# Odd mixer: the gate half and the retention values are projected in 512-column row products, with weights loaded by contraction block and one shared value tile

A Trainium2 kernel in Tile, reviewed for correctness before it was run.

## The reference

~~~python
import math
import jax, jax.numpy as jnp
from jax import lax
import numpy as np
D_MODEL = 1024
BATCH = 1
SEQ = 1024
DEPTH = 2
CHUNK = 64
Q_BLOCK = 128
HEAD_DIM = 64
A_HEADS = 4
A_VDIM = 2 * HEAD_DIM
B_HEADS = 8
B_LEFT_CHUNKS = 8
REL_CLIP = 128
C_HEADS = 4
C_QK_DIM = 64
C_V_DIM = 128
D_CHUNK = 128
D_GROUPS = 4
D_WIDTH = 512
D_FF = -(-(8 * D_MODEL) // (3 * 256)) * 256
A_W = A_HEADS * A_VDIM
B_W = B_HEADS * HEAD_DIM
C_W = C_HEADS * C_V_DIM
C_QK_W = C_HEADS * C_QK_DIM
IN_EVEN = 3 * A_W + 3 * B_W
IN_ODD = 2 * C_QK_W + 2 * C_W + 2 * D_WIDTH
MIX_EVEN = A_W + B_W
MIX_ODD = C_W + D_WIDTH
N_EVEN = (DEPTH + 1) // 2
N_ODD = DEPTH // 2
ALPHA = (2.0 * DEPTH) ** 0.25
BETA = (8.0 * DEPTH) ** -0.25
LN_EPS = 1e-5
NEG_INF = -1e30
kernel_name = 'hybrid_streaming_diffattn_band_retnet_sgu'
def layer_norm(x, g, b):
    xf = x.astype(jnp.float32)
    mu = jnp.mean(xf, -1, keepdims=True)
    var = jnp.mean(jnp.square(xf - mu), -1, keepdims=True)
    return ((xf - mu) * lax.rsqrt(var + LN_EPS)).astype(x.dtype) * g + b
def rms_norm(x, g):
    xf = x.astype(jnp.float32)
    return (xf * lax.rsqrt(jnp.mean(xf * xf, -1, keepdims=True) + LN_EPS)).astype(x.dtype) * g
def group_norm_heads(x, g, b):
    xf = x.astype(jnp.float32)
    mu = jnp.mean(xf, -1, keepdims=True)
    var = jnp.mean(jnp.square(xf - mu), -1, keepdims=True)
    y = ((xf - mu) * lax.rsqrt(var + LN_EPS)).astype(x.dtype)
    return y.reshape(x.shape[0], x.shape[1], -1) * g + b
def alibi_slopes(n_heads):
    return 2.0 ** (-8.0 * jnp.arange(1, n_heads + 1, dtype=jnp.float32) / n_heads)
def diff_attention(q, k, v, lam, lam_init, subln_g):
    bsz, seq, h, _, d = q.shape
    nb = seq // Q_BLOCK
    kpos = jnp.arange(seq)
    slopes = alibi_slopes(h)
    scale = d ** -0.5
    def one_block(args):
        qb, i = args
        tq = i * Q_BLOCK + jnp.arange(Q_BLOCK)
        s = jnp.einsum('bqhmd,bkhmd->bhmqk', qb, k).astype(jnp.float32) * scale
        dist = jnp.abs(tq[:, None] - kpos[None, :]).astype(jnp.float32)
        allowed = (kpos[None, :] // CHUNK) <= (tq[:, None] // CHUNK)
        bias = jnp.where(allowed[None], -slopes[:, None, None] * dist[None], NEG_INF)
        p = jax.nn.softmax(s + bias[None, :, None], axis=-1)
        w = (p[:, :, 0] - lam * p[:, :, 1]).astype(v.dtype)
        return jnp.einsum('bhqk,bkhe->bqhe', w, v)
    qbs = q.reshape(bsz, nb, Q_BLOCK, h, 2, d).swapaxes(0, 1)
    o = lax.map(one_block, (qbs, jnp.arange(nb)))
    o = o.swapaxes(0, 1).reshape(bsz, seq, h, 2 * d)
    o = rms_norm(o, subln_g) * (1.0 - lam_init)
    return o.reshape(bsz, seq, h * 2 * d)
def band_attention(q, k, v, rel_bias):
    bsz, seq, h, d = q.shape
    nc = seq // CHUNK
    nband = B_LEFT_CHUNKS + 1
    pad = B_LEFT_CHUNKS * CHUNK
    band = nband * CHUNK
    rel = pad + jnp.arange(CHUNK)[:, None] - jnp.arange(band)[None, :]
    bias = rel_bias.astype(jnp.float32)[:, jnp.clip(rel, -REL_CLIP, REL_CLIP) + REL_CLIP]
    key_pos = (jnp.arange(nc)[:, None] - B_LEFT_CHUNKS) * CHUNK + jnp.arange(band)[None, :]
    valid = key_pos >= 0
    scale = d ** -0.5
    def one_seq(args):
        qs, ks, vs = args
        qc = qs.reshape(nc, CHUNK, h, d)
        kp = jnp.pad(ks, ((pad, 0), (0, 0), (0, 0))).reshape(nc + B_LEFT_CHUNKS, CHUNK, h, d)
        vp = jnp.pad(vs, ((pad, 0), (0, 0), (0, 0))).reshape(nc + B_LEFT_CHUNKS, CHUNK, h, d)
        kb = jnp.concatenate([kp[j:j + nc] for j in range(nband)], axis=1)
        vb = jnp.concatenate([vp[j:j + nc] for j in range(nband)], axis=1)
        s = jnp.einsum('cqhd,ckhd->hcqk', qc, kb).astype(jnp.float32) * scale + bias[:, None]
        s = jnp.where(valid[None, :, None, :], s, NEG_INF)
        p = jax.nn.softmax(s, axis=-1).astype(vs.dtype)
        return jnp.einsum('hcqk,ckhd->cqhd', p, vb).reshape(seq, h * d)
    return lax.map(one_seq, (q, k, v))
def retention(q, k, v):
    bsz, seq, h, dk = q.shape
    dv = v.shape[-1]
    nc = seq // CHUNK
    log_gamma = jnp.log(1.0 - 2.0 ** (-5.0 - jnp.arange(h, dtype=jnp.float32)))
    idx = jnp.arange(CHUNK, dtype=jnp.float32)
    diff = idx[:, None] - idx[None, :]
    decay_mask = jnp.where(diff >= 0, jnp.exp(log_gamma[:, None, None] * jnp.maximum(diff, 0.0)), 0.0)
    q_decay = jnp.exp(log_gamma[:, None] * (idx + 1.0))
    k_decay = jnp.exp(log_gamma[:, None] * (CHUNK - 1.0 - idx))
    chunk_decay = jnp.exp(log_gamma * CHUNK)
    def to_chunks(t):
        return t.astype(jnp.float32).reshape(bsz, nc, CHUNK, h, t.shape[-1]).transpose(1, 0, 3, 2, 4)
    qc, kc, vc = to_chunks(q), to_chunks(k * dk ** -0.5), to_chunks(v)
    scores = jnp.einsum('cbhld,cbhmd->cbhlm', qc, kc) * decay_mask
    inner = jnp.einsum('cbhlm,cbhme->cbhle', scores, vc)
    kv = jnp.einsum('cbhmd,hm,cbhme->cbhde', kc, k_decay, vc)
    def step(state, kv_c):
        return chunk_decay[None, :, None, None] * state + kv_c, state
    _, prev = lax.scan(step, jnp.zeros((bsz, h, dk, dv), jnp.float32), kv)
    cross = jnp.einsum('cbhld,cbhde->cbhle', qc, prev) * q_decay[:, :, None]
    o = (inner + cross).transpose(1, 0, 3, 2, 4).reshape(bsz, seq, h, dv)
    return o.astype(q.dtype)
def spatial_gating(z, w_s, b_s, ln_g, ln_b):
    bsz, seq, _ = z.shape
    u, v = jnp.split(z, 2, axis=-1)
    v = layer_norm(v, ln_g, ln_b)
    gw = D_WIDTH // D_GROUPS
    vc = v.reshape(bsz, seq // D_CHUNK, D_CHUNK, D_GROUPS, gw)
    causal = jnp.tril(jnp.ones((D_CHUNK, D_CHUNK), dtype=bool))
    ws = jnp.where(causal[None], w_s, 0)
    mixed = jnp.einsum('gts,bnsgc->bntgc', ws, vc) + b_s.T[:, :, None]
    return u * mixed.reshape(bsz, seq, D_WIDTH)
def swiglu(x, w_gate, w_up, w_down):
    return (jax.nn.silu(x @ w_gate) * (x @ w_up)) @ w_down
def setup_inputs(seed: int = 0) -> dict:
    key = jax.random.key(seed)
    ks = jax.random.split(key, 26)
    f32 = jnp.float32
    def nrm(k, shape, std):
        return jax.random.normal(k, shape, f32) * std
    ne, no = N_EVEN, N_ODD
    return {
        'x': nrm(ks[0], (BATCH, SEQ, D_MODEL), 1.0),
        'w_in_even': nrm(ks[1], (ne, D_MODEL, IN_EVEN), D_MODEL ** -0.5),
        'lam_q1': nrm(ks[2], (ne, HEAD_DIM), 0.1),
        'lam_k1': nrm(ks[3], (ne, HEAD_DIM), 0.1),
        'lam_q2': nrm(ks[4], (ne, HEAD_DIM), 0.1),
        'lam_k2': nrm(ks[5], (ne, HEAD_DIM), 0.1),
        'diff_subln_g': 1.0 + nrm(ks[6], (ne, A_VDIM), 0.02),
        'rel_bias': nrm(ks[7], (ne, B_HEADS, 2 * REL_CLIP + 1), 0.1),
        'w_out_even': nrm(ks[8], (ne, MIX_EVEN, D_MODEL), BETA * MIX_EVEN ** -0.5),
        'w_in_odd': nrm(ks[9], (no, D_MODEL, IN_ODD), D_MODEL ** -0.5),
        'ret_gn_g': 1.0 + nrm(ks[10], (no, C_W), 0.02),
        'ret_gn_b': nrm(ks[11], (no, C_W), 0.02),
        'sgu_ln_g': 1.0 + nrm(ks[12], (no, D_WIDTH), 0.02),
        'sgu_ln_b': nrm(ks[13], (no, D_WIDTH), 0.02),
        'sgu_w': nrm(ks[14], (no, D_GROUPS, D_CHUNK, D_CHUNK), D_CHUNK ** -0.5),
        'sgu_b': 1.0 + nrm(ks[15], (no, D_GROUPS, D_CHUNK), 0.02),
        'w_out_odd': nrm(ks[16], (no, MIX_ODD, D_MODEL), BETA * MIX_ODD ** -0.5),
        'ln_mix_g': 1.0 + nrm(ks[17], (DEPTH, D_MODEL), 0.02),
        'ln_mix_b': nrm(ks[18], (DEPTH, D_MODEL), 0.02),
        'ffn_w_gate': nrm(ks[19], (DEPTH, D_MODEL, D_FF), D_MODEL ** -0.5),
        'ffn_w_up': nrm(ks[20], (DEPTH, D_MODEL, D_FF), D_MODEL ** -0.5),
        'ffn_w_down': nrm(ks[21], (DEPTH, D_FF, D_MODEL), BETA * D_FF ** -0.5),
        'ln_ffn_g': 1.0 + nrm(ks[22], (DEPTH, D_MODEL), 0.02),
        'ln_ffn_b': nrm(ks[23], (DEPTH, D_MODEL), 0.02),
    }
def reference(x, w_in_even, lam_q1, lam_k1, lam_q2, lam_k2, diff_subln_g, rel_bias, w_out_even,
              w_in_odd, ret_gn_g, ret_gn_b, sgu_ln_g, sgu_ln_b, sgu_w, sgu_b, w_out_odd,
              ln_mix_g, ln_mix_b, ffn_w_gate, ffn_w_up, ffn_w_down, ln_ffn_g, ln_ffn_b):
    bsz, seq, _ = x.shape
    for l in range(DEPTH):
        j = l // 2
        if l % 2 == 0:
            hproj = x @ w_in_even[j]
            qa, ka, va, qb, kb, vb = jnp.split(
                hproj, [A_W, 2 * A_W, 3 * A_W, 3 * A_W + B_W, 3 * A_W + 2 * B_W], axis=-1)
            lam_init = 0.8 - 0.6 * math.exp(-0.3 * l)
            lam = (jnp.exp(jnp.sum(lam_q1[j].astype(jnp.float32) * lam_k1[j].astype(jnp.float32)))
                   - jnp.exp(jnp.sum(lam_q2[j].astype(jnp.float32) * lam_k2[j].astype(jnp.float32)))
                   + lam_init)
            o_a = diff_attention(qa.reshape(bsz, seq, A_HEADS, 2, HEAD_DIM),
                                 ka.reshape(bsz, seq, A_HEADS, 2, HEAD_DIM),
                                 va.reshape(bsz, seq, A_HEADS, A_VDIM),
                                 lam, lam_init, diff_subln_g[j])
            o_b = band_attention(qb.reshape(bsz, seq, B_HEADS, HEAD_DIM),
                                 kb.reshape(bsz, seq, B_HEADS, HEAD_DIM),
                                 vb.reshape(bsz, seq, B_HEADS, HEAD_DIM),
                                 rel_bias[j])
            mix = jnp.concatenate([o_a, o_b], axis=-1) @ w_out_even[j]
        else:
            hproj = x @ w_in_odd[j]
            qc, kc, vc, gc, zd = jnp.split(
                hproj, [C_QK_W, 2 * C_QK_W, 2 * C_QK_W + C_W, 2 * C_QK_W + 2 * C_W], axis=-1)
            o_c = retention(qc.reshape(bsz, seq, C_HEADS, C_QK_DIM),
                            kc.reshape(bsz, seq, C_HEADS, C_QK_DIM),
                            vc.reshape(bsz, seq, C_HEADS, C_V_DIM))
            o_c = group_norm_heads(o_c, ret_gn_g[j], ret_gn_b[j]) * jax.nn.silu(gc)
            o_d = spatial_gating(jax.nn.gelu(zd), sgu_w[j], sgu_b[j], sgu_ln_g[j], sgu_ln_b[j])
            mix = jnp.concatenate([o_c, o_d], axis=-1) @ w_out_odd[j]
        x = layer_norm(ALPHA * x + mix, ln_mix_g[l], ln_mix_b[l])
        x = layer_norm(ALPHA * x + swiglu(x, ffn_w_gate[l], ffn_w_up[l], ffn_w_down[l]),
                       ln_ffn_g[l], ln_ffn_b[l])
    return x
_first_inputs = setup_inputs
def setup_inputs(seed=0):
    import zlib
    import numpy as np
    out = dict(_first_inputs(seed))
    spreads = {}
    factors = {'lam_q2': 2.72,
     'lam_k2': 7.811,
     'diff_subln_g': 8.0,
     'rel_bias': 28.696,
     'ret_gn_g': 40.054,
     'ret_gn_b': 39.857,
     'sgu_ln_g': 56.643,
     'sgu_ln_b': 55.802,
     'sgu_b': 40.024}
    for name, (base, spread) in spreads.items():
        noise = np.random.default_rng([zlib.crc32(name.encode()), seed]).standard_normal(out[name].shape)
        drawn = base * np.exp(spread * noise) if base else spread * noise
        out[name] = __import__('jax').numpy.asarray(drawn.astype(out[name].dtype))
    for name, factor in factors.items():
        out[name] = (out[name] * factor).astype(out[name].dtype)
    return out
_narrow_inputs = setup_inputs
def setup_inputs(seed=0):
    out = dict(_narrow_inputs(seed))
    wider = {'ret_gn_g': 5.46, 'ret_gn_b': 5.45, 'sgu_ln_g': 5.69, 'sgu_ln_b': 5.67, 'sgu_b': 5.54}
    for name, times in wider.items():
        mean = out[name].mean()
        out[name] = (mean + times * (out[name] - mean)).astype(out[name].dtype)
    return out
_drawn_inputs = setup_inputs
def setup_inputs(seed=0):
    import zlib
    import numpy as np
    out = dict(_drawn_inputs(seed))
    spreads = {}
    factors = {}
    for name, (base, spread) in spreads.items():
        noise = np.random.default_rng([zlib.crc32(name.encode()), seed]).standard_normal(out[name].shape)
        drawn = base * np.exp(spread * noise) if base else spread * noise
        out[name] = __import__('jax').numpy.asarray(drawn.astype(out[name].dtype))
    for name, factor in factors.items():
        out[name] = (out[name] * factor).astype(out[name].dtype)
    return out
~~~

## The kernel before

This version passed the check below.

Parts that the change does not touch are left out, as marked.

~~~python
import math
from contextlib import ExitStack
import numpy as np
import concourse.bass as bass
import concourse.tile as tile
from concourse import mybir
from concourse.masks import make_identity
from concourse._compat import with_exitstack
F32 = mybir.dt.float32
F32R = mybir.dt.float32r
AF = mybir.ActivationFunctionType
ALU = mybir.AluOpType
PSUM = bass.MemoryType.PSUM
DRAM = bass.MemoryType.DRAM
P = 128
D = 1024
KT = D // P
SEQ = 1024
NB = SEQ // P
DEPTH = 2
D_FF = 2816
ALPHA = (2.0 * DEPTH) ** 0.25
LAM_INIT = 0.8 - 0.6 * math.exp(0.0)
EPS = 1e-5
AHEAD = 2
NEG = -1e30
PASSES = ((0, 0), (0, 1), (1, 0))
# ... lines 28 to 34 left out
):
    nc = tc.nc
    V, A, G, T, S = nc.vector, nc.scalar, nc.gpsimd, nc.tensor, nc.sync
    const = ctx.enter_context(tc.tile_pool(name="const", bufs=1))
    xpool = ctx.enter_context(tc.tile_pool(name="xpool", bufs=4))
    wpool = ctx.enter_context(tc.tile_pool(name="wpool", bufs=8))
    rpool = ctx.enter_context(tc.tile_pool(name="rpool", bufs=3))
    small = ctx.enter_context(tc.tile_pool(name="small", bufs=4))
    small.tile([P, 1], F32, tag="pad", name="pad")
    dpool = ctx.enter_context(tc.tile_pool(name="dpool", bufs=1, space=DRAM))
    mmp = ctx.enter_context(tc.tile_pool(name="mmp", bufs=2, space=PSUM))
    nhalf = const.tile([P, 8], F32, name="nhalf")
    V.memset(nhalf[:, 0:4], -0.5)
    V.memset(nhalf[:, 4:8], -0.125)
    ident = const.tile([P, P], F32, name="ident")
    make_identity(nc, ident)
    nident = const.tile([P, P], F32R, name="nident")
    V.tensor_scalar_mul(nident, ident, -1.0)
    def mm_tile(name):
        return mmp.tile([P, 512], F32, tag="mm", name=name)
# ... lines 55 to 59 left out
    def w_unit(name, base=False):
# ... lines 61 to 63 left out
        return (wpool if i < 8 else more_w[-1][0]).tile([P, 2, 512], F32R, tag="w", name=f"w_{name}")
    def raw_tile(name):
        i = turn[1] % (3 + (more_r[-1][1] if more_r else 0))
        turn[1] += 1
        return (rpool if i < 3 else more_r[-1][0]).tile([P, 1024], F32, tag="raw", name=name)
    def load_raw(view, name):
# ... lines 70 to 75 left out
        return raw
    def load_w(view, name, pick=None):
        raw = load_raw(view, name)
        r = []
# ... lines 80 to 83 left out
        return r
    def col_w(dram, c0, name):
        return load_w(dram[:, c0:c0 + P].rearrange("(k p) f -> p k f", p=P), name)
    def col2_w(dram, c0, name, pick=None):
        r = []
        for i in (0, 1):
            r += load_w(dram[512 * i:512 * i + 512, c0:c0 + 256].rearrange("(k p) f -> p k f", p=P), f"{name}_{i}", pick)
        return r
    def gemm_T(ps, w, xh):
        n = 0
        for k in range(KT):
# ... lines 95 to 98 left out
            if k < KT - 1:
                yield 0.65
    def gemm_R(ps, ws, xh, b4):
        n = 0
        for k in range(KT):
# ... lines 104 to 112 left out
    def x_tile(name, pool=None, tag="xT"):
        return (pool or xpool).tile([P, 4, 2, 512], F32R, tag=tag, name=name)
    def new_x(name):
        return [[x_tile(f"{name}_{h}{c}") for c in (0, 1)] for h in (0, 1)]
    def row_to_x(row, xt, b4, tpool, name, tag="tr", pe=False):
        ps = tpool.tile([P, 4, P], F32, tag=tag, name=f"xt_{name}")
# ... lines 119 to 128 left out
    def ln_stats(src, n, name, st=None):
        s0, st = st, small.tile([P, n, 6], F32, tag="st", name=f"st_{name}")
# ... lines 131 to 134 left out
        mv = small.tile([P, 2], F32, tag="mv", name=f"mv_{name}")
        V.bn_aggr(mv, st.rearrange("p a b -> p (a b)"))
        rstd = small.tile([P, 1], F32, tag="rstd", name=f"rstd_{name}")
# ... lines 138 to 140 left out
    def layer_norm(row, gb, n, name, act=False, st=None):
        mv, rstd = ln_stats(row, n, name, st)
        if act:
            nm = small.tile([P, 1], F32, tag="c", name=f"nm_{name}")
# ... lines 145 to 151 left out
    def load_gb(pool, g, b, n, name):
        r = []
        for i, a in enumerate((g, b)):
            t = pool.tile([P, n], F32, tag=f"gb{i}_{n}", name=f"gb{i}_{name}")
# ... lines 156 to 158 left out
    class OutProj:
        def __init__(self, dram, res, name):
            self.dram, self.res, self.name, self.y = dram, res, name, [None, None]
            self.xo, self.w = [[], []], [[], []]
            self.o_rows = dpool.tile([KT, P, SEQ], F32, name=f"o_rows_{name}")
# ... lines 164 to 198 left out
        def first(self):
# ... lines 200 to 203 left out
            self.part = [xpool.tile([P, 4, 1024], F32, tag="xT", name=f"part_{self.name}_{h}") for h in (0, 1)]
# ... lines 205 to 228 left out
    def even_mixer():
        with ExitStack() as st:
            vp = st.enter_context(tc.tile_pool(name="e_v", bufs=11))
            qp = st.enter_context(tc.tile_pool(name="e_qk", bufs=2))
            op_ = st.enter_context(tc.tile_pool(name="e_o", bufs=2))
            sp = st.enter_context(tc.tile_pool(name="e_s", bufs=2 * AHEAD + 2))
            bp = st.enter_context(tc.tile_pool(name="e_bias", bufs=2))
            tp = st.enter_context(tc.tile_pool(name="e_t", bufs=6))
            cp = st.enter_context(tc.tile_pool(name="e_c", bufs=1))
            scp = st.enter_context(tc.tile_pool(name="e_ps", bufs=3, space=PSUM))
            trp = st.enter_context(tc.tile_pool(name="e_tr", bufs=2, space=PSUM))
            pvp = st.enter_context(tc.tile_pool(name="e_pv", bufs=1, space=PSUM))
            xT = new_x("x0")
            def load_row(t):
                row = sp.tile([P, 1024], F32, tag="s", name=f"x_{t}") if t < 6 else raw_tile(f"x_{t}")
                S.dma_start(row, x[0, t * P:(t + 1) * P, :])
                return row
            def transposed_row(t, row):
                for c in (0, 1):
                    ps = scp.tile([P, 4, P], F32, tag="sc", name=f"xps_{t}_{c}")
# ... lines 249 to 267 left out
            def project(u):
                k2 = qp.tile([P, 2, SEQ], F32R, tag="k", name=f"k_{u}")
                q2 = [None, None]
                qks[u] = q2, k2
                def product(nm, h):
# ... lines 273 to 275 left out
                    if nm == "q":
                        q = q2[h] = qp.tile([P, 4, 512], F32R, tag="q", name=f"q_{u}_{h}", bufs=3)
# ... lines 278 to 286 left out
                def values(ts):
                    ws = weights("v", u)
                    vt = vts.setdefault(u // 2, [])
                    for t in ts:
                        ps = mm_tile("vps")
                        yield from gemm_R(ps[:, :256], ws, xT[t // 4], t % 4)
                        if u < 4:
                            if t % 2 == 0:
                                two = vp.tile([P, 2, 256], F32, tag="v", name=f"v_{u}_{t}")
                            vt.append(two[:, t % 2])
                            A.copy(vt[t], ps[:, :256])
                        else:
                            vt.append(vp.tile([P, 2, 256], F32R, tag="v", name=f"v_{u}_{t}"))
# ... lines 300 to 307 left out
            def begin(u):
                if u < 4:
                    bias = biases[u] = bp.tile([P, 1024], F32, tag="bias", name=f"ab_{u}")
# ... lines 311 to 313 left out
                bias = biases[u] = bp.tile([P, 2, 512], F32, tag="bias", name=f"bb_{u}")
                for m in (0, 1):
                    hd = 2 * (u - 4) + m
                    rv = tp.tile([P, 256], F32, tag="rv", name=f"rv_{hd}", bufs=1)
# ... lines 318 to 324 left out
            class Block:
# ... lines 326 to 337 left out
                def scores(self):
# ... lines 339 to 342 left out
                    self.mx = small.tile([P, 2], F32, tag="mx", name=f"mx_{self.nm}")
                    self.sm = small.tile([P, 2], F32, tag="sm", name=f"sm_{self.nm}")
                    self.s = [sp.tile([P, 1024], F32, tag="s", name=f"s_{self.nm}_{m}") for m in (0, 1)]
                    m2 = small.tile([P, 2, 2], F32, tag="m2", name=f"m2_{self.nm}")
                    q, qb = q2[i // 4], slice(i % 4 * P, i % 4 * P + P)
                    at = 0
                    for c, n in enumerate(self.cuts):
                        kb = slice(self.j0 * P + at, self.j0 * P + at + n)
                        sc = [scp.tile([P, 512], F32, tag="sc", name=f"sc_{self.nm}_{m}_{c}") for m in (0, 1)]
# ... lines 352 to 371 left out
                    self.rs = small.tile([P, 2], F32, tag="rs", name=f"rs_{self.nm}")
                    V.reciprocal(self.rs, self.sm)
                    if self.a:
                        c = small.tile([P, 1], F32, tag="c", name=f"c_{self.nm}")
# ... lines 376 to 382 left out
                def transposes(self, z):
                    g, n = self.groups[z]
                    ps = trp.tile([P, 4, P], F32, tag="tr", name=f"pt_{self.nm}_{z}")
# ... lines 386 to 390 left out
                    if not self.a:
                        hi, lo = (tp.tile([P, 4, P], F32R, tag="pt", name=f"pts_{self.nm}_{z}{b}") for b in (0, 1))
# ... lines 393 to 395 left out
                    pt = tp.tile([P, 4, P], F32, tag="pt", name=f"pts_{self.nm}_{z}")
# ... lines 397 to 401 left out
                def weighted(self, z, pt):
                    g, n = self.groups[z]
                    if z == 0:
                        self.o = pvp.tile([P, 2, P], F32, tag="pv", name=f"pv_{self.nm}")
# ... lines 406 to 414 left out
                def scale(self):
                    osb = self.osb = tp.tile([P, P], F32, tag="osb", name=f"osb_{self.nm}", bufs=2)
                    o, rs = self.o[:, 0], self.rs
                    sq = small.tile([P, 1], F32, tag="sq", name=f"sq_{self.nm}")
# ... lines 419 to 422 left out
                def dst(self):
                    if self.i % 4 == 0:
                        oTu[self.u, self.i // 4] = op_.tile([P, 512], F32, tag="oT", name=f"oT_{self.nm}")
# ... lines 426 to 430 left out
                def out(self):
                    ps = trp.tile([P, P], F32, tag="tr", name=f"ot_{self.nm}")
# ... lines 433 to 441 left out
                def values(self, last):
                    G_ = len(self.groups)
                    pts = []
                    lag = 1 if self.a else 2
                    for z in range(G_ + lag):
                        if z < G_:
                            pts.append(self.transposes(z))
                            yield self.t_p * self.groups[z][1]
                        if z == G_ // 2 and last is not None and last.a:
                            last.out()
                            yield 0.107
# ... lines 453 to 457 left out
                    else:
                        self.evacuate()
            rows = [load_row(t) for t in range(4)]
            weights("q", 0)
            rows += [load_row(t) for t in range(4, NB)]
            for t in range(4):
                transposed_row(t, rows[t])
            def projections():
                for u in range(8):
                    yield from project(u)
                yield from op.first()
            fill = projections()
            due = {5: 4, 8: 5, 11: 6, 13: 7}
            for n in range(32):
                next(fill)
                if n in due:
                    transposed_row(due[n], rows[due[n]])
            lv = tp.tile([P, 4, 64], F32, tag="rv", name="lv", bufs=1)
            for j, a in enumerate((lam_q1, lam_k1, lam_q2, lam_k2)):
                S.dma_start(lv[:, j], a[0].partition_broadcast(P))
            ld = small.tile([P, 2], F32, tag="rs", name="ld")
# ... lines 479 to 482 left out
            nlam = cp.tile([P, 1], F32, name="nlam")
            V.tensor_sub(nlam, ld[:, 1:2], ld[:, 0:1])
            V.tensor_scalar_add(nlam, nlam, -LAM_INIT)
            g8 = cp.tile([P, 1], F32, name="g8")
            S.dma_start(g8, diff_subln_g.rearrange("a p -> p a"))
            V.tensor_scalar_mul(g8, g8, 1.0 - LAM_INIT)
            blocks = [Block(u, i) for u in range(8) for i in range(NB)]
            N = len(blocks)
            S_ = N + AHEAD
# ... lines 492 to 503 left out
            def emit(gens, rate):
                nonlocal owed, done
                while gens:
                    for g in list(gens):
                        cost = next(g, None)
                        if cost is None:
                            while g in gens:
                                gens.remove(g)
# ... lines 512 to 517 left out
            for t in range(S_):
                s = blocks[t] if t < N else None
                p = blocks[t - AHEAD] if 0 <= t - AHEAD < N else None
                q = blocks[t - AHEAD - 1] if 0 <= t - AHEAD - 1 < N else None
                level = max((w - done + sum(main[t:d + 1])) / (d + 1 - t) for w, d in due if d >= t)
                rate = max(level - main[t], 0) / main[t]
# ... lines 524 to 526 left out
            op.middle()
            return op
    def odd_mixer(xT, zw0, res):
        with ExitStack() as st:
            p2 = st.enter_context(tc.tile_pool(name="o_2", bufs=2))
            cp = st.enter_context(tc.tile_pool(name="o_c", bufs=1))
            p1 = st.enter_context(tc.tile_pool(name="o_1", bufs=1))
            smp = st.enter_context(tc.tile_pool(name="o_ps", bufs=4, space=PSUM))
            trp = st.enter_context(tc.tile_pool(name="o_tr", bufs=2, space=PSUM))
            w_in = w_in_odd[0]
            op = OutProj(w_out_odd[0], res, "o")
            op_ = st.enter_context(tc.tile_pool(name="o_o", bufs=2))
            decay = cp.tile([P, 4, P], F32, name="decay")
            S.dma_start(decay, c_decay)
            qdec = cp.tile([P, 2, P], F32, name="qdec")
            S.dma_start(qdec, c_qdec)
            kdec = cp.tile([P, 4], F32, name="kdec")
            S.dma_start(kdec, c_kdec)
            gng = cp.tile([P, 4], F32, name="gng")
            S.dma_start(gng, ret_gn_g[0].rearrange("(h p) -> p h", p=P))
            gnb = cp.tile([P, 4], F32, name="gnb")
            S.dma_start(gnb, ret_gn_b[0].rearrange("(h p) -> p h", p=P))
            lngb = load_gb(cp, sgu_ln_g[0], sgu_ln_b[0], 512, "sgu")
            bsb = cp.tile([P, 4, P], F32, name="bsb")
            S.dma_start(bsb, sgu_b[0].partition_broadcast(P))
            wsr = p2.tile([P, 4, P], F32, tag="tmp", name="wsr")
            S.dma_start(wsr, sgu_w[0].rearrange("g t s -> t g s"))
            G.affine_select(out=wsr, in_=wsr, pattern=[[0, 4], [-1, P]], compare_op=ALU.is_ge, fill=0.0, base=0,
                            channel_multiplier=1)
            wsT = cp.tile([P, 4, P], F32, name="wsT")
            zv = p1.tile([P, NB, 512], F32, name="zv")
            def ws_transposed():
                ps = trp.tile([P, 4, P], F32, tag="tr", name="wsps")
                for g in range(4):
                    T.transpose(ps[:, g], wsr[:, g], ident)
                A.copy(wsT, ps)
                yield 0.44
            def gate():
                zw = [zw0, col2_w(w_in, 2304, "zv1")]
                for g in (0, 1):
                    for t in (4, 5, 6, 7, 0, 1, 2, 3):
                        ps = mm_tile("zps")
                        yield from gemm_R(ps[:, :256], zw[g], xT[t // 4], t % 4)
                        if g == 0:
                            A.copy(zv[:, t, :256], ps[:, :256])
                        else:
                            A.activation(zv[:, t, 256:], ps[:, :256], AF.Gelu_apprx_tanh)
                            A.activation(zv[:, t, :256], zv[:, t, :256], AF.Gelu_apprx_tanh)
                            layer_norm(zv[:, t], lngb, 1, f"sgu{t}")
                        yield 0.33
            def proj_T(c0, name, evac):
                w = col_w(w_in, c0, name)
                for h in (0, 1):
                    ps = mm_tile(f"{name}ps")
                    yield from gemm_T(ps, w, xT[h])
                    evac(ps, slice(h * 512, (h + 1) * 512))
                    yield 0.65
            class Retention:
                def __init__(self, p):
                    self.p = p
                def qkv(self):
                    p = self.p
                    qT = self.qT = p2.tile([P, SEQ], F32, tag="qT", name=f"oq_{p}")
                    kT = self.kT = p2.tile([P, SEQ], F32, tag="kT", name=f"ok_{p}")
                    yield from proj_T(p * P, f"oq{p}", lambda ps, sl: A.copy(qT[:, sl], ps))
                    yield from proj_T(256 + p * P, f"ok{p}", lambda ps, sl: A.copy(kT[:, sl], ps))
                    self.qd = p2.tile([P, NB, P], F32, tag="qd", name=f"qd_{p}")
                    V.tensor_mul(self.qd, qT.rearrange("p (c l) -> p c l", c=NB),
                                 qdec[:, p:p + 1, :].broadcast_to([P, NB, P]))
                    v = self.v = p2.tile([P, NB, 256], F32, tag="v", name=f"ov_{p}")
                    ws = col2_w(w_in, 512 + 256 * p, f"ov{p}")
                    for t in range(NB):
                        ps = mm_tile("ovps")
                        yield from gemm_R(ps[:, :256], ws, xT[t // 4], t % 4)
                        A.copy(v[:, t], ps[:, :256])
                        yield 0.33
                def gates(self):
                    gt = self.gt = p1.tile([P, 2, SEQ], F32, tag="gt", name=f"og_{self.p}")
                    for z in (0, 1):
                        yield from proj_T(1024 + (2 * self.p + z) * P, f"og{self.p}{z}",
                                          lambda ps, sl, z=z: A.activation(gt[:, z, sl], ps, AF.Silu))
                def states(self):
                    p = self.p
                    kr = p1.tile([P, NB, P], F32, tag="kr", name=f"kr_{p}")
                    for g in (0, 1):
                        ps = trp.tile([P, 4, P], F32, tag="tr", name=f"krps_{p}")
                        for j in range(4):
                            T.transpose(ps[:, j], self.kT[:, (4 * g + j) * P:(4 * g + j + 1) * P], ident)
                        for z in (0, 1):
                            V.tensor_scalar_mul(kr[:, 4 * g:4 * g + 4, z * 64:(z + 1) * 64], ps[:, :, z * 64:(z + 1) * 64],
                                                kdec[:, 2 * p + z:2 * p + z + 1])
                        yield 0.3
                    sts = self.sts = p1.tile([P, NB, P], F32, tag="sts", name=f"sts_{p}")
                    V.memset(sts[:, 0], 0.0)
                    for c in range(NB - 1):
                        ps = smp.tile([P, 2, P], F32, tag="sm", name=f"kv_{p}_{c}")
                        T.matmul(ps.rearrange("p a b -> p (a b)"), kr[:, c], self.v[:, c], start=True, stop=True)
                        for z in (0, 1):
                            r = slice(z * 64, (z + 1) * 64)
                            V.scalar_tensor_tensor(sts[r, c + 1], sts[r, c], (1.0 - 2.0 ** (-5.0 - (2 * p + z))) ** P,
                                                   ps[r, z], op0=ALU.mult, op1=ALU.add)
                        yield 0.3
                def scores(self, i):
                    z, c4 = i % 2, 4 * (i // 2)
                    h, r = 2 * self.p + z, slice(z * 64, (z + 1) * 64)
                    nm = f"{self.p}_{i}"
                    ps = smp.tile([P, 4, P], F32, tag="sm", name=f"rs_{nm}")
                    for e in range(4):
                        sl = slice((c4 + e) * P, (c4 + e + 1) * P)
                        T.matmul(ps[:, e], self.kT[r, sl], self.qT[r, sl], start=True, stop=True)
                    sT = self.sT[i] = p2.tile([P, 4, P], F32, tag="sT", name=f"sT_{nm}")
                    V.tensor_mul(sT, ps, decay[:, h:h + 1, :].broadcast_to([P, 4, P]))
                def values(self, i):
                    z, c4 = i % 2, 4 * (i // 2)
                    r = slice(z * 64, (z + 1) * 64)
                    nm = f"{self.p}_{i}"
                    po = smp.tile([P, 4, P], F32, tag="sm", name=f"ro_{nm}")
                    for e in range(4):
                        T.matmul(po[:, e], self.sT[i][:, e], self.v[:, c4 + e, z * P:(z + 1) * P], start=e == 0, stop=False,
                                 skip_group_check=True)
                    for e in range(4):
                        T.matmul(po[:, e], self.qd[r, c4 + e], self.sts[r, c4 + e], start=False, stop=e == 3,
                                 skip_group_check=True)
                    mv = small.tile([P, 4, 2], F32, tag="mv4", name=f"mv4_{nm}")
                    for e in range(4):
                        s6 = small.tile([P, 6], F32, tag="s6", name=f"s6_{nm}_{e}")
                        V.bn_stats(s6, po[:, e])
                        V.bn_aggr(mv[:, e], s6)
                    rstd = small.tile([P, 4], F32, tag="rstd4", name=f"rstd4_{nm}")
                    V.tensor_scalar_add(rstd, mv[:, :, 1], EPS)
                    G.tensor_tensor(rstd, rstd, nhalf[:, 0:4], op=ALU.pow)
                    orow = self.orow[i] = p2.tile([P, 4, P], F32, tag="orow", name=f"orow_{nm}")
                    for e in range(4):
                        V.tensor_scalar(orow[:, e], po[:, e], mv[:, e, 0:1], rstd[:, e:e + 1],
                                        op0=ALU.subtract, op1=ALU.mult)
                def out(self, i):
                    z, c4 = i % 2, 4 * (i // 2)
                    h = 2 * self.p + z
                    pt = trp.tile([P, 4, P], F32, tag="tr", name=f"rt_{self.p}_{i}")
                    for e in range(4):
                        T.transpose(pt[:, e], self.orow[i][:, e], ident)
                    sl = slice(c4 * P, (c4 + 4) * P)
                    dst = self.oT[z][:, sl]
                    V.tensor_scalar(dst, pt.rearrange("p a b -> p (a b)"), gng[:, h:h + 1], gnb[:, h:h + 1],
# ... lines 671 to 673 left out
                def heads(self):
                    self.sT, self.orow = {}, {}
                    yield from self.states()
                    self.oT = [op_.tile([P, SEQ], F32, tag="oT", name=f"oTr_{self.p}{z}") for z in (0, 1)]
                    for i in range(6):
# ... lines 679 to 687 left out
            def mix(g):
                uT = uTs[g] = p2.tile([P, SEQ], F32, tag="uT", name=f"uT_{g}")
                yield from proj_T(1536 + g * P, f"u{g}", lambda ps, sl: A.activation(uT[:, sl], ps, AF.Gelu_apprx_tanh))
            def mixed(g):
                oT = op_.tile([P, SEQ], F32, tag="oT", name=f"oTm_{g}")
                for h in (0, 1):
                    ps = smp.tile([P, 4, P], F32, tag="sm", name=f"mix_{g}_{h}")
                    for n in range(4):
                        T.matmul(ps[:, n], zv[:, 4 * h + n, g * P:(g + 1) * P], wsT[:, g], start=True, stop=True)
                    tmp = p2.tile([P, 4, P], F32, tag="tmp", name=f"mixs_{g}_{h}")
                    V.tensor_add(tmp, ps, bsb[:, g:g + 1, :].broadcast_to([P, 4, P]))
                    sl = slice(h * 512, (h + 1) * 512)
                    V.tensor_mul(oT[:, sl], tmp.rearrange("p a b -> p (a b)"), uTs[g][:, sl])
                    op.take(4 + g, h, oT[:, sl])
                    yield 0.85
            def weave(main, fill, rate):
                owed = 0.0
                for gen in main:
                    for cost in gen:
                        owed += cost * rate
                        while owed > 0 and fill:
                            c = next(fill[0], None)
                            if c is None:
                                fill.pop(0)
                            else:
# ... lines 713 to 715 left out
            uTs = {}
            r0, r1 = Retention(0), Retention(1)
            weave([], [gate()], 0)
            weave([ws_transposed()], [r0.qkv()], 1.0)
            weave([r0.heads()], [r0.gates(), r1.qkv()], 3.6)
            weave([r1.heads()], [r1.gates(), mix(0), mix(1)], 2.4)
            first = op.first()
            for g in range(4):
                weave([mixed(g)], [mix(g + 2)] if g < 2 else [first] if g == 3 else [], 5.0)
            op.middle()
            return op
    def rest(layer, op, ahead=None):
        NF = D_FF // P
        last = ahead is None
        mix_rows = dpool.tile([NB, P, 1024], F32, name=f"mix_rows{layer}")
        NP = NF // 2
        h_ops = dpool.tile([7, NP, P, 512], F32, name=f"h_ops{layer}")
        d_ops = dpool.tile([2, NP, P, 1024], F32, name=f"d_ops{layer}")
        scratch = None if ahead is None else dpool.tile([NB, P, 1024], F32, name="scratch")
        with ExitStack() as st:
            ypool = st.enter_context(tc.tile_pool(name=f"y{layer}", bufs=2))
            y = op.y = [ypool.tile([P, 4, 1024], F32, tag="y", name=f"ym{layer}_{h}") for h in (0, 1)]
            more_r.append((st.enter_context(tc.tile_pool(name=f"fr{layer}", bufs=1)), 1))
            accp = st.enter_context(tc.tile_pool(name=f"facc{layer}", bufs=4, space=PSUM))
            trp = st.enter_context(tc.tile_pool(name=f"ftr{layer}", bufs=2, space=PSUM))
            X = [None] * 8
            def product(ps, w, i, first=True, more=False):
                n = 0
                for k in range(4):
                    for a, b in PASSES:
                        T.matmul(ps, w[:, a, k * P:(k + 1) * P], X[i][:, k, b, :], start=first and n == 0,
                                 stop=n == 11, skip_group_check=more or not first)
                        n += 1
            def kf(t):
                return t.rearrange("p (k f) -> p k f", k=4)
            def operand(src, i, nm):
                u = w_unit(f"{nm}_{i}")
                split(u.rearrange("p z (k f) -> p z k f", k=4), src)
                return u
            def start(dram, p, nm):
                r0, r1 = (kf(load_raw(dram[512 * i:512 * i + 512, 256 * p:256 * p + 256]
                                      .rearrange("(k p) f -> p k f", p=P), f"{nm}_{i}")) for i in (0, 1))
                return r0, r1, operand(r0[:, :, :P], 1, nm), operand(r1[:, :, :P], 2, nm)
            def first_two(m, nm):
                bx = accp.tile([P, 512], F32, tag="acc", name=f"bx_{nm}")
                product(bx, m[2], 1, more=True)
                bz = mm_tile(f"bz_{nm}")
                product(bz, m[3], 2)
                return bx, bz
            def others(m, banks, c, cp, nm):
                r0, r1 = m[:2]
                bx, bz = banks
                wa0, wb0, wa1, wb1 = r0[:, :, :P], r0[:, :, P:], r1[:, :, :P], r1[:, :, P:]
                A.copy(c[0], bx)
                V.tensor_add(c[0], bz, c[0])
                s1 = cp.tile([P, 512], F32, tag="s1", name=f"s1_{nm}", bufs=1)
                s2 = cp.tile([P, 512], F32, tag="s2", name=f"s2_{nm}", bufs=1)
# ... lines 773 to 780 left out
                o3 = operand(wa1, 3, nm)
                product(bx, o6, 6, first=False)
                A.copy(c[1], bx)
                bv = mm_tile(f"bv_{nm}")
                product(bv, o4, 4)
                product(bx, o7, 7, first=False)
                A.copy(c[2], bx)
                bw = accp.tile([P, 512], F32, tag="acc", name=f"bw_{nm}")
                product(bw, o5, 5, more=True)
                V.tensor_add(c[3], bw, c[2])
                V.tensor_sub(c[2], c[2], bv)
                product(bw, o3, 3, first=False)
                V.tensor_add(c[1], bw, c[1])
            def down_ops(p):
# ... lines 795 to 803 left out
            with ExitStack() as sa:
                tpool = sa.enter_context(tc.tile_pool(name=f"fT{layer}", bufs=3))
                cp = sa.enter_context(tc.tile_pool(name=f"fc{layer}", bufs=1))
                with ExitStack() as sl:
                    gp = sl.enter_context(tc.tile_pool(name=f"fg{layer}", bufs=1))
                    tr = sl.enter_context(tc.tile_pool(name=f"ftr_{layer}", bufs=2))
                    gb = load_gb(gp, ln_mix_g[layer], ln_mix_b[layer], 1024, f"mix{layer}")
                    X[1], X[2], X[6] = (x_tile(f"xs{layer}_{i}", tpool, "T") for i in (1, 2, 6))
                    for h in (0, 1):
                        for b4 in range(4):
# ... lines 814 to 826 left out
                            else:
                                t1, t4 = y[0][:, b4, :512], y[0][:, b4, 512:]
                                V.tensor_sub(t1, row[:, :512], t1)
                                t2 = tr.tile([P, 512], F32, tag="t2", name=f"t2_{nm}")
                                V.tensor_sub(t2, row[:, 512:], t1)
                                V.tensor_sub(t4, t2, t4)
                                t3 = tr.tile([P, 512], F32, tag="t3", name=f"t3_{nm}")
# ... lines 834 to 842 left out
                with ExitStack() as sl:
                    cp2 = sl.enter_context(tc.tile_pool(name=f"fcc{layer}", bufs=1))
                    more_w.append((sl.enter_context(tc.tile_pool(name=f"fw{layer}", bufs=4)), 4))
                    for p in range(NF // 2):
                        c0 = (cp2 if p % 2 else cp).tile([P, 2, 512], F32, tag="c0", name=f"c0_{layer}_{p}")
                        cy = ypool.tile([P, 6, 512], F32, tag="y", name=f"cy_{layer}_{p}")
# ... lines 849 to 871 left out
            with ExitStack() as sl:
                hp = sl.enter_context(tc.tile_pool(name=f"fh{layer}", bufs=11))
                gp = sl.enter_context(tc.tile_pool(name=f"fgg{layer}", bufs=1))
                more_w.append((sl.enter_context(tc.tile_pool(name=f"fww{layer}", bufs=6)), 6))
                gb = load_gb(gp, ln_ffn_g[layer], ln_ffn_b[layer], 1024, f"ffn{layer}")
                y = [ypool.tile([P, 4, 1024], F32, tag="y", name=f"yf_{layer}_{h}") for h in (0, 1)]
# ... lines 878 to 890 left out
                def transposed(h, b4):
                    for c in (0, 1) if not last else ():
                        row_to_x(y[h][:, b4, c * 512:(c + 1) * 512], xn[h][c], b4, trp, f"f{layer}{h}{b4}{c}", pe=h == 1)
                def sum_up(i, b4, ps):
                    def first(h, c):
# ... lines 896 to 911 left out
                    elif i == 2:
                        more(0, ca)
                        st0[b4] = small.tile([P, 6], F32, tag="s6", name=f"st0_{layer}_{b4}")
# ... lines 915 to 922 left out
                for i in (1, 5, 6, 3, 7, 2, 4):
                    end = i == 4
                    if end and not last:
                        loaded = ahead()
                        turn[0] = 4
                    if i == 7 and not last:
                        xn = new_x("xn")
                    hs, ds = [], []
                    spare = [t[:, z] for t in (x_tile(f"sp{layer}_{z}") for z in range(4)) for z in range(4)] \
                        if end and last else []
                    for q in range(0, NP, 2):
                        n = min(2, NP - q)
                        raws = [load_raw(src.rearrange("q p t -> p q t"), f"{nm}{layer}_{i}_{q}")
                                for nm, src in (("h", h_ops[i - 1, q:q + n]), ("d", d_src[i][q:q + n]))]
                        for j in range(n):
                            ht = spare.pop() if spare else hp.tile([P, 2, 512], F32R, tag="h", name=f"h{layer}_{i}_{q + j}")
                            split(ht, raws[0][:, j * 512:(j + 1) * 512])
                            hs.append(ht)
                            dt = spare.pop() if len(spare) > NP - q - j - 1 else w_unit(f"d{layer}_{i}_{q + j}")
                            split(dt, raws[1][:, j * 512:(j + 1) * 512])
                            ds.append(dt)
                    side = i in (1, 6, 7, 4)
                    fresh = i not in (6, 7, 3)
                    if fresh:
                        bank[side] = [accp.tile([P, 512], F32, tag="acc", name=f"pd_{layer}_{i}_{b4}") if side else
                                      mm_tile(f"pd_{layer}_{i}_{b4}") if b4 < 2 else
                                      trp.tile([P, 512], F32, tag="tr", name=f"pd_{layer}_{i}_{b4}") for b4 in range(4)]
                    if i == 1:
                        for t in range(NB):
                            S.dma_start(y[t // 4][:, t % 4], mix_rows[t])
                    def part(k, b4):
                        for n, (a, b) in enumerate(PASSES):
                            T.matmul(bank[side][b4], hs[k][:, a, b4 * P:(b4 + 1) * P], ds[k][:, b],
                                     start=fresh and k == 0 and n == 0, stop=k == NP - 1 and n == 2, skip_group_check=True)
                    if end:
                        for b4 in range(4):
# ... lines 959 to 973 left out
            more_r.pop()
            return None if last else (xn, loaded, scratch)
    with tc.manual_schedule(engines={mybir.EngineType.PE}):
        op = even_mixer()
    zw0 = lambda: col2_w(w_in_odd[0], 2048, "zv0", lambda name: w_unit(name, base=True))
    xn, zw0, scratch = rest(0, op, zw0)
    with tc.manual_schedule(engines={mybir.EngineType.PE}):
        op = odd_mixer(xn, zw0, lambda t, sl: scratch[t:t + 2, :, sl].rearrange("a p f -> p a f"))
    rest(1, op)
_INS = ['x', 'w_in_even', 'lam_q1', 'lam_k1', 'lam_q2', 'lam_k2', 'diff_subln_g', 'rel_bias', 'w_out_even',
        'w_in_odd', 'ret_gn_g', 'ret_gn_b', 'sgu_ln_g', 'sgu_ln_b', 'sgu_w', 'sgu_b', 'w_out_odd',
        'ln_mix_g', 'ln_mix_b', 'ffn_w_gate', 'ffn_w_up', 'ffn_w_down', 'ln_ffn_g', 'ln_ffn_b']
_OUTS = [((1, 1024, 1024), 'float32')]
def _constants():
    a, c = np.arange(P)[:, None], np.arange(SEQ)[None, :]
    dist = np.abs(SEQ - P + a - c).astype(np.float64)
    alibi = np.stack([-8.0 * 2.0 ** (-8.0 * h / 4) * dist for h in range(1, 5)]).astype(np.float32)
    lg = np.log(1.0 - 2.0 ** (-5.0 - np.arange(4, dtype=np.float64)))
    m, l = np.arange(P)[:, None], np.arange(P)[None, :]
    decay = np.stack([np.where(l >= m, np.exp(g * np.maximum(l - m, 0)), 0.0) * 0.125 for g in lg], 1)
    qdec = np.stack([np.repeat(np.exp(lg[2 * p:2 * p + 2, None] * (np.arange(P)[None, :] + 1.0)), 64, 0) for p in (0, 1)], 1)
    kdec = np.stack([np.exp(g * (P - 1.0 - np.arange(P))) * 0.125 for g in lg], 1)
    return {'c_alibi': alibi, 'c_decay': decay.astype(np.float32), 'c_qdec': qdec.astype(np.float32),
            'c_kdec': kdec.astype(np.float32)}
def kernel(**inputs):
    import concourse.bacc as _bacc
    from concourse.bass_utils import run_bass_kernel_spmd as _run
    nc = _bacc.Bacc("TRN2", target_bir_lowering=False, num_devices=1, dynamic_dma_scratch_size=1024)
    given = {n: np.ascontiguousarray(inputs[n]) for n in _INS}
    given['rel_bias'] = np.ascontiguousarray(given['rel_bias'][0][:, np.minimum(np.arange(384), 256)])
    given.update(_constants())
    arrays, args = {}, []
    for name, a in given.items():
        arrays[f"in_{name}_dram"] = a
        args.append(nc.dram_tensor(f"in_{name}_dram", a.shape, mybir.dt.from_np(a.dtype), kind="ExternalInput").ap())
    for i, (shape, dtype) in enumerate(_OUTS):
        dt = mybir.dt.from_np(np.dtype(dtype))
        args.append(nc.dram_tensor(f"out_{i}_dram", shape, dt, kind="ExternalOutput").ap())
    with tile.TileContext(nc, schedule_with_timeline_sim=True) as tc:
        tile_trunk(tc, *args)
    r = _run(nc, [arrays], core_ids=[0])
    return r.results[0]["out_0_dram"]
~~~

## The change

The gate half of `zd` and the retention values are each projected for all 512 columns at once, so every matmul streams 512 columns instead of 256 and half as many are issued. `row_w` loads weights as two 128-row blocks of 512 contiguous columns, and `rows` runs the contraction outermost over four PSUM banks, one per 128-row block of a sequence half. The two halves alternate between the four `sm` banks and the two `mm` plus two `tr` banks, so that evacuating one half overlaps the products of the other. Both retention passes read slices of one value tile `v`, and `qkv` shrinks to `qk` with a lower weave rate.

~~~diff
--- before.py
+++ after.py
@@ -525,8 +525,10 @@
                 emit(v + s, rate)
             run(fill)
             op.middle()
             return op
+    def row_w(k, c0, name, pick=None):
+        return load_w(w_in_odd[0][k * P:(k + 2) * P, c0:c0 + 512].rearrange("(k p) f -> p k f", p=P), f"{name}_{k}", pick)
     def odd_mixer(xT, zw0, res):
         with ExitStack() as st:
             p2 = st.enter_context(tc.tile_pool(name="o_2", bufs=2))
             cp = st.enter_context(tc.tile_pool(name="o_c", bufs=1))
@@ -554,27 +556,40 @@
             G.affine_select(out=wsr, in_=wsr, pattern=[[0, 4], [-1, P]], compare_op=ALU.is_ge, fill=0.0, base=0,
                             channel_multiplier=1)
             wsT = cp.tile([P, 4, P], F32, name="wsT")
             zv = p1.tile([P, NB, 512], F32, name="zv")
+            v = p1.tile([P, NB, 512], F32, name="ov")
             def ws_transposed():
                 ps = trp.tile([P, 4, P], F32, tag="tr", name="wsps")
                 for g in range(4):
                     T.transpose(ps[:, g], wsr[:, g], ident)
                 A.copy(wsT, ps)
                 yield 0.44
-            def gate():
-                zw = [zw0, col2_w(w_in, 2304, "zv1")]
-                for g in (0, 1):
-                    for t in (4, 5, 6, 7, 0, 1, 2, 3):
-                        ps = mm_tile("zps")
-                        yield from gemm_R(ps[:, :256], zw[g], xT[t // 4], t % 4)
-                        if g == 0:
-                            A.copy(zv[:, t, :256], ps[:, :256])
-                        else:
-                            A.activation(zv[:, t, 256:], ps[:, :256], AF.Gelu_apprx_tanh)
-                            A.activation(zv[:, t, :256], zv[:, t, :256], AF.Gelu_apprx_tanh)
-                            layer_norm(zv[:, t], lngb, 1, f"sgu{t}")
-                        yield 0.33
+            def rows(ws, h, ps):
+                for k in range(KT):
+                    for b4 in range(4):
+                        for n, (a, b) in enumerate(PASSES):
+                            T.matmul(ps[b4], xT[h][k // 4][:, k % 4, a, b4 * P:(b4 + 1) * P], ws[k][:, b],
+                                     start=k == 0 and n == 0, stop=k == KT - 1 and n == 2)
+            def all_rows():
+                zw = zw0 + [w for k in (4, 6) for w in row_w(k, 2048, "zw")]
+                for h in (1, 0):
+                    ps = [smp.tile([P, 512], F32, tag="sm", name=f"zps{h}{b4}") if h else
+                          (mm_tile(f"zps{h}{b4}") if b4 < 2 else trp.tile([P, 512], F32, tag="tr", name=f"zps{h}{b4}"))
+                          for b4 in range(4)]
+                    rows(zw, h, ps)
+                    for b4 in range(4):
+                        t = 4 * h + b4
+                        A.activation(zv[:, t], ps[b4], AF.Gelu_apprx_tanh)
+                        layer_norm(zv[:, t], lngb, 1, f"sgu{t}")
+                vw = [w for k in range(0, KT, 2) for w in row_w(k, 512, "ow")]
+                for h in (1, 0):
+                    ps = [smp.tile([P, 512], F32, tag="sm", name=f"ovps{h}{b4}") if h else
+                          (mm_tile(f"ovps{h}{b4}") if b4 < 2 else trp.tile([P, 512], F32, tag="tr", name=f"ovps{h}{b4}"))
+                          for b4 in range(4)]
+                    rows(vw, h, ps)
+                    for b4 in range(4):
+                        A.copy(v[:, 4 * h + b4], ps[b4])
             def proj_T(c0, name, evac):
                 w = col_w(w_in, c0, name)
                 for h in (0, 1):
                     ps = mm_tile(f"{name}ps")
@@ -583,24 +598,17 @@
                     yield 0.65
             class Retention:
                 def __init__(self, p):
                     self.p = p
-                def qkv(self):
+                def qk(self):
                     p = self.p
                     qT = self.qT = p2.tile([P, SEQ], F32, tag="qT", name=f"oq_{p}")
                     kT = self.kT = p2.tile([P, SEQ], F32, tag="kT", name=f"ok_{p}")
                     yield from proj_T(p * P, f"oq{p}", lambda ps, sl: A.copy(qT[:, sl], ps))
                     yield from proj_T(256 + p * P, f"ok{p}", lambda ps, sl: A.copy(kT[:, sl], ps))
                     self.qd = p2.tile([P, NB, P], F32, tag="qd", name=f"qd_{p}")
                     V.tensor_mul(self.qd, qT.rearrange("p (c l) -> p c l", c=NB),
                                  qdec[:, p:p + 1, :].broadcast_to([P, NB, P]))
-                    v = self.v = p2.tile([P, NB, 256], F32, tag="v", name=f"ov_{p}")
-                    ws = col2_w(w_in, 512 + 256 * p, f"ov{p}")
-                    for t in range(NB):
-                        ps = mm_tile("ovps")
-                        yield from gemm_R(ps[:, :256], ws, xT[t // 4], t % 4)
-                        A.copy(v[:, t], ps[:, :256])
-                        yield 0.33
                 def gates(self):
                     gt = self.gt = p1.tile([P, 2, SEQ], F32, tag="gt", name=f"og_{self.p}")
                     for z in (0, 1):
                         yield from proj_T(1024 + (2 * self.p + z) * P, f"og{self.p}{z}",
@@ -619,9 +627,9 @@
                     sts = self.sts = p1.tile([P, NB, P], F32, tag="sts", name=f"sts_{p}")
                     V.memset(sts[:, 0], 0.0)
                     for c in range(NB - 1):
                         ps = smp.tile([P, 2, P], F32, tag="sm", name=f"kv_{p}_{c}")
-                        T.matmul(ps.rearrange("p a b -> p (a b)"), kr[:, c], self.v[:, c], start=True, stop=True)
+                        T.matmul(ps.rearrange("p a b -> p (a b)"), kr[:, c], v[:, c, 256 * p:256 * p + 256], start=True, stop=True)
                         for z in (0, 1):
                             r = slice(z * 64, (z + 1) * 64)
                             V.scalar_tensor_tensor(sts[r, c + 1], sts[r, c], (1.0 - 2.0 ** (-5.0 - (2 * p + z))) ** P,
                                                    ps[r, z], op0=ALU.mult, op1=ALU.add)
@@ -637,13 +645,13 @@
                     sT = self.sT[i] = p2.tile([P, 4, P], F32, tag="sT", name=f"sT_{nm}")
                     V.tensor_mul(sT, ps, decay[:, h:h + 1, :].broadcast_to([P, 4, P]))
                 def values(self, i):
                     z, c4 = i % 2, 4 * (i // 2)
-                    r = slice(z * 64, (z + 1) * 64)
+                    h, r = 2 * self.p + z, slice(z * 64, (z + 1) * 64)
                     nm = f"{self.p}_{i}"
                     po = smp.tile([P, 4, P], F32, tag="sm", name=f"ro_{nm}")
                     for e in range(4):
-                        T.matmul(po[:, e], self.sT[i][:, e], self.v[:, c4 + e, z * P:(z + 1) * P], start=e == 0, stop=False,
+                        T.matmul(po[:, e], self.sT[i][:, e], v[:, c4 + e, h * P:(h + 1) * P], start=e == 0, stop=False,
                                  skip_group_check=True)
                     for e in range(4):
                         T.matmul(po[:, e], self.qd[r, c4 + e], self.sts[r, c4 + e], start=False, stop=e == 3,
                                  skip_group_check=True)
@@ -714,11 +722,11 @@
                 for gen in fill:
                     run(gen)
             uTs = {}
             r0, r1 = Retention(0), Retention(1)
-            weave([], [gate()], 0)
-            weave([ws_transposed()], [r0.qkv()], 1.0)
-            weave([r0.heads()], [r0.gates(), r1.qkv()], 3.6)
+            all_rows()
+            weave([ws_transposed()], [r0.qk()], 1.0)
+            weave([r0.heads()], [r0.gates(), r1.qk()], 2.4)
             weave([r1.heads()], [r1.gates(), mix(0), mix(1)], 2.4)
             first = op.first()
             for g in range(4):
                 weave([mixed(g)], [mix(g + 2)] if g < 2 else [first] if g == 3 else [], 5.0)
@@ -974,9 +982,9 @@
             more_r.pop()
             return None if last else (xn, loaded, scratch)
     with tc.manual_schedule(engines={mybir.EngineType.PE}):
         op = even_mixer()
-    zw0 = lambda: col2_w(w_in_odd[0], 2048, "zv0", lambda name: w_unit(name, base=True))
+    zw0 = lambda: [w for k in (0, 2) for w in row_w(k, 2048, "zw", lambda name: w_unit(name, base=True))]
     xn, zw0, scratch = rest(0, op, zw0)
     with tc.manual_schedule(engines={mybir.EngineType.PE}):
         op = odd_mixer(xn, zw0, lambda t, sl: scratch[t:t + 2, :, sl].rearrange("a p f -> p a f"))
     rest(1, op)
~~~

## The check

The check is the build for the chip, then a run in the instruction-level simulator with its race detector on. The run must end, and the outputs must be finite and agree with the reference within bounds. The ways it can end:

A. it passes
B. a data race: two accesses to the same memory (SBUF, PSUM or DRAM) that nothing orders, a PSUM bank conflict among them
C. a semaphore race: a wait that different increments can meet, or an increment or clear that is not ordered with a wait and can change what the wait sees
D. deadlock or hang: instructions wait on each other for ever, whether the build finds the cycle, the simulator stops, or the run times out
E. NaN or inf turns up in an output or on the way
F. wrong values: finite, but they differ from the reference by more than the check allows
G. a read of memory that was never written or still holds another tile's data, or an access out of bounds
H. the build refuses the kernel: no space, an operand or instruction that the hardware rules do not allow, or a check of the builder such as low-precision accumulation
I. the chip stops the program with an error

## The review, before the run

**Weight units.** `row_w` yields a view [128, 2, 512], 1024 elements per partition, so `load_w` cuts it into two units of one contraction block each. `zw0` covers k = 0..3, `row_w(4)` and `row_w(6)` give 4..7, and `vw` gives 0..7. Hence `ws[k][:, b]` is block k with 512 columns. The shape [p, 2, 512] already passes through `load_raw` for the `h_ops` loads. The bodies of `load_w` and `load_raw` are not shown; a unit as one half of the raw tile is what `col_w` and `col2_w` imply.

**Columns.** The odd projection splits as q 0, k 256, v 512, g 1024, u 1536 and gate half 2048 to 2560. Offsets 2048 and 512 with width 512 are right.

**`w` slots.** `ahead()` still takes four base units and two raw tiles, so the end of `rest(0)` and `turn[0] = 4` see the same counts. In `all_rows`, 4 + 4 = 8 units fill the eight `wpool` slots. `vw` is written after both `rows(zw, h, ps)` calls in code, so each of its units waits only for an earlier PE read. The fixed PE order closes no cycle. Raw tiles are consumed by their split at once, so three slots suffice.

**PSUM.** The banks are 2 (`mm`) + 4 (`sm`) + 2 (`tr`) = 8. Each `ps[b4]` is [128, 512] fp32, exactly one bank. The Trainium skill's "PSUM — Partial Sum Buffer" says a starting matmul clears written bits over its whole bank on the quadrants it writes. The four interleaved groups sit in four banks, so none clears another. `start=k == 0 and n == 0` and `stop=k == KT - 1 and n == 2` each occur once per bank. Interleaving groups across banks without `skip_group_check` looks already practised, since `gemm_T` yields in mid-group to other work.

**PSUM reuse.** `ovps1*` takes the `sm` banks after the Gelu reads of `zps1*`, and `ovps0*` takes `mm` and `tr` after those of `zps0*`. `ws_transposed` takes `tr` after `A.copy(v[:, 4 * h + b4], ps[b4])`. At no point in code order are more tiles live than slots.

**Operands.** `xT[h][k // 4][:, k % 4, a, b4 * P:(b4 + 1) * P]` matches `x_tile`'s [P, 4, 2, 512]. fp32r matmuls of 512 columns already run in `part`. The three passes are the same hi/lo products as before.

**`zv`.** The old code copied columns 0–255 and applied Gelu later. Now Gelu reads all 512 from PSUM before `layer_norm(zv[:, t], ...)`. The values are the same, and all eight t are written.

**`v`.** All eight row blocks are written before any reader and never rewritten. `v[:, c, 256 * p:256 * p + 256]` covers heads 2p and 2p+1. `h * P` with `h = 2 * self.p + z` selects the same head as the old `z * P` inside the pass. No visible nested function rebinds `v`.

**SBUF.** `v` costs 8·512·4 = 16 KiB in a one-buffer pool. The removed `p2` tag cost 2·8 KiB. The total is unchanged, and no other `p1` tag collides.

**Weave rate, the least trusted place.** `out` very probably reads `self.gt`, so `gates` must have emitted its evacuations before each `out(i)` is traced. Otherwise the read would precede the write. Dropping 3.6 to 2.4 delays those writes. `gates` costs 4·5.2 = 20.8, first in the fill list. `states` yields 9·0.3 = 2.7, which at 2.4 buys 6.48, past the first 5.2 evacuation. The later points depend on hidden lines of `heads`. However, `weave([r1.heads()], [r1.gates(), mix(0), mix(1)], 2.4)` already ran this pairing at this rate, also with `gates` first and the debt starting at zero. The visible costs do not depend on `p`, so the order repeats one that passed. `r1.qk()` is drained by `run(gen)` before `r1.heads()`.

Chances: A 92%, B 1%, C 0.5%, D 2%, E 0.5%, F 1%, G 1.5%, H 1.5%, I 0%.

Forecast: A

## The result

The version passed the check. It also gave the right result on a Trainium2 chip.

## Why

The kernel passed the check and gave the right result on the chip. No run with a part left out is shown, so what follows is read from the code and agrees with that result.

**Accumulation in `rows`.** The contraction is outermost, so four groups are open at once. They are safe because each `ps[b4]` is its own [128, 512] fp32 tile, one full bank. In each bank `start=k == 0 and n == 0` is true once and `stop=k == KT - 1 and n == 2` is true once, over 8 × 3 = 24 products. With `start=k == 0` the second and third passes would each have overwritten the product before. With `start=n == 0` only the last block would have survived. Packing two groups into one bank would have let the second start clear the first group's bits. By the accumulation rule each of these slips would give finite, wrong numbers; none was run, and `rows` does not pass `skip_group_check`, so the group check might have refused some of them first.

**Banks.** The pools hold 2 + 4 + 2 = 8 banks. Half 1 uses the four `sm` banks; half 0 uses the two `mm` and two `tr` banks. The `ovps` tiles take the same slots after `A.activation(zv[:, t], ps[b4], AF.Gelu_apprx_tanh)` has read the `zps` tiles. Tile orders a slot's next first write behind the last reader. The matmuls that those evacuations wait for stand earlier in the fixed PE order, so these slot waits show no cycle.

**Weight units.** The old gate code held four units of `zw0` and four of `zv1`. The new one holds four from `for k in (0, 2)` and four from `for k in (4, 6)`, again eight in an eight-slot pool. The eight `vw` units come after both `rows(zw, h, ps)` calls, so their slots are freed by PE reads that are earlier in code. Had `vw` been loaded before those calls, its splits would have needed slots whose readers came later. Tile writes one tag's tiles in code order, but those readers would still have been emitted after the waiting writes; whether that would have deadlocked is not run.

**Indices.** A unit is now one contraction block with 512 columns, so `ws[k][:, b]` fits `xT[h][k // 4][:, k % 4, a, ...]`. The offsets 2048 and 512 match the reference's split of `hproj`. With one shared `v`, the pass offset moves into the reader: `v[:, c, 256 * p:256 * p + 256]` and `v[:, c4 + e, h * P:(h + 1) * P]` with `h, r = 2 * self.p + z, ...`. Leaving the old `z * P` would have made the second pass read heads 0 and 1: finite and wrong.

**Lifetime of `v`.** It is written once for all eight row blocks and never rewritten, so one buffer is enough. It takes 16 KiB per partition, as the two removed 8 KiB slots did. Placing it in `p2`, with two buffers, would have taken 32 KiB; whether that fits is not run.

**Weave rate.** `gates` stays first in the fill list, and rate 2.4 is the one already used with `r1.heads()`. `r1.qk()` is drained by `run(gen)` before the second pass begins.

The evidence does not settle how much slack the rate leaves, since part of `heads` is left out. It also does not settle how far the errors stay from the bounds, or whether the change is faster.

## On a chip

The Trainium skill's "PSUM — Partial Sum Buffer" says the chip does not guard the written bits: a wrong clear gives wrong numbers and no error, so it takes a comparison with a reference to see it. The chip run gave the right result, and by the code every bank's group in `rows` opens with a starting matmul, so bits left by an earlier kernel do not matter to it.

## The review in hindsight

The forecast was right. Two steps decided it: counting one start and one stop per bank with each bank a separate tile, and counting eight weight units against eight slots. The head index was also closed by a line, `h, r = 2 * self.p + z, slice(z * 64, (z + 1) * 64)`.

The least trusted place, the drop from 3.6 to 2.4, was closed by comparison with `weave([r1.heads()], [r1.gates(), mix(0), mix(1)], 2.4)`, which had passed in the version before. That is sound as far as the visible costs go, since they do not depend on `p`.

One step was thinner than it reads: that `out` reads `self.gt` is an inference, marked "very probably", because those lines are left out. The argument holds either way, as the order of emission repeats one that passed, provided the costs in the lines of `heads` left out do not depend on `p` either.

## What to carry to other kernels

When a contraction loop is moved outside several outputs whose groups each have a start of their own and write the same quadrants, give each open group its own bank and count one start and one stop per bank. When per-pass tiles become one shared tile, check that every reader's slice gained the pass offset. Recount pool slots and bytes before and after. When the rate of interleaved emission changes, find which generator must have emitted its writes before the other emits its reads, and look for an order that already passed.
